# A change to a kernel

A Trainium2 kernel in raw Bass. Each change is traced through the code before it is run; then its result is given, and at the end why.

## The inputs

From the reference program:

~~~python
D_MODEL = 1024
BATCH = 1
SEQ = 512
DEPTH = 4
CHUNK = 64
N_MIXERS = 3
N_A = (DEPTH + 2) // 3
N_B = (DEPTH + 1) // 3
N_C = DEPTH // 3
EPS = 1e-6
ROPE_THETA = 500000.0
GM_BLOCK = 128
GM_HID = 2 * D_MODEL
GM_GROUPS = 8
SSD_D_INNER = 2 * D_MODEL
SSD_HEAD_DIM = 64
SSD_HEADS = SSD_D_INNER // SSD_HEAD_DIM
SSD_GROUPS = 8
SSD_STATE = 128
SSD_CONV = 4
SSD_CHUNK = 128
SSD_CONV_CH = SSD_D_INNER + 2 * SSD_GROUPS * SSD_STATE
SSD_IN = SSD_D_INNER + SSD_CONV_CH + SSD_HEADS
DSA_HEADS = 16
DSA_KV_HEADS = 4
DSA_HEAD_DIM = 64
DSA_IDX_HEADS = 8
DSA_IDX_DIM = 64
DSA_TOPK_MAX = 256
DSA_QBLOCK = 128
DSA_Q_W = DSA_HEADS * DSA_HEAD_DIM
DSA_KV_W = DSA_KV_HEADS * DSA_HEAD_DIM
DSA_QI_W = DSA_IDX_HEADS * DSA_IDX_DIM
DSA_IN = DSA_Q_W + 2 * DSA_KV_W + DSA_QI_W + DSA_IDX_DIM + DSA_IDX_HEADS
MEM_LEN = 256
XA_HEADS = 4
XA_HEAD_DIM = 128
XA_W = XA_HEADS * XA_HEAD_DIM
FFN_HID = 4 * D_MODEL
kernel_name = 'hybrid_chunk_causal_encoder'
~~~

The reference program's inputs, by name, type and shape:

~~~text
x: float32 [1, 512, 1024]
mem: float32 [1, 256, 1024]
positions: int32 [1, 512]
norm_mix: float32 [4, 1024]
gm_w_in: float32 [2, 1024, 4096]
gm_v_norm: float32 [2, 2048]
gm_w_s: float32 [2, 8, 128, 128]
gm_b_s: float32 [2, 8, 128]
gm_w_out: float32 [2, 2048, 1024]
ssd_w_in: float32 [1, 1024, 6176]
ssd_conv_w: float32 [1, 4, 4096]
ssd_conv_b: float32 [1, 4096]
ssd_dt_bias: float32 [1, 32]
ssd_a_log: float32 [1, 32]
ssd_d: float32 [1, 32]
ssd_out_norm: float32 [1, 2048]
ssd_w_out: float32 [1, 2048, 1024]
dsa_w_in: float32 [1, 1024, 2120]
dsa_q_norm: float32 [1, 64]
dsa_k_norm: float32 [1, 64]
dsa_kidx_norm: float32 [1, 64]
dsa_w_out: float32 [1, 1024, 1024]
norm_xa: float32 [4, 1024]
norm_mem: float32 [4, 1024]
xa_w_q: float32 [4, 1024, 512]
xa_w_kv: float32 [4, 1024, 1024]
xa_q_norm: float32 [4, 128]
xa_k_norm: float32 [4, 128]
xa_w_out: float32 [4, 512, 1024]
norm_ffn: float32 [4, 1024]
ffn_w_up: float32 [4, 1024, 4096]
ffn_w_down: float32 [4, 4096, 1024]
~~~

## The kernel

This version passes the check below. Parts that the changes do not touch are left out, as marked.

~~~python
from contextlib import ExitStack
import concourse.bass as bass
import numpy as np
from concourse import mybir
F32 = mybir.dt.float32
F32R = mybir.dt.float32r
I32 = mybir.dt.int32
ALU = mybir.AluOpType
ACT = mybir.ActivationFunctionType
AX = mybir.AxisListType.X
ds = bass.ds
P = 128
# ... lines 13 to 15 left out
TT = S // P
# ... lines 17 to 35 left out
TAB_DQ, TAB_DK, TAB_DI = 88, 89, 90
# ... lines 37 to 41 left out
PRB = 4
DH = 16
DI_H = 8
DSCALE = 64 ** -0.5
# ... lines 46 to 60 left out
PAR_CW, PAR_CB, PAR_A, PAR_D, PAR_G = 0, 16, 20, 36, 38
# ... lines 62 to 85 left out
def build(nc, t, out, phases):
# ... lines 87 to 103 left out
    with ExitStack() as ctx:
        top = [16512]
        def sb(name, shape, dt=F32, at=None):
            size = 4 * int(np.prod(shape[1:]))
            offset = top[0] if at is None else at
            if at is None:
                top[0] += (size + 31) // 32 * 32
            h = nc.alloc_sbuf_tensor_at(name, shape, dt, offset=offset)
            where[name] = offset
            return h
# ... lines 114 to 126 left out
        k_t = sb("k_t", [P, XH, MEM])
        v_m = sb("v_m", [P, MT, 512])
        ws_t = sb("ws_t", [P, GM_G, P], at=where["k_t"])
        bs_b = sb("bs_b", [P, GM_G, P], at=where["v_m"])
        tmp = sb("tmp", [P, 2, S])
        sq = [sb(f"sq{i}", [P, 2, S]) for i in range(2)]
        cst = sb("cst", [P, 5 * P + 8])
        tab = [sb("tab0", [P, P]), sb("tab1", [P, TAB1_ROWS]), sb("tab2", [P, P])]
        var = sb("var", [P, 16])
        rs = sb("rs", [P, 16])
        soft = sb("soft", [P, 2, 3, 4])
        rinv = sb("rinv", [P, 2, 4])
        q_scale = sb("q_scale", [P, XH, TT])
        nh16 = sb("nh16", [P, 16])
        big = top[0]
        top[0] += 65536
        a_log = sb("a_log", [P, 1])
        dt_bias = sb("dt_bias", [P, 1])
        neg_a = sb("neg_a", [P, 1])
        d_pair = sb("d_pair", [2, 16])
        d_col = sb("d_col", [P, 16])
        dta_tok = sb("dta_tok", [P, 2, TT, NHEAD])
        dec_tok = sb("dec_tok", [P, TT, NHEAD])
        cd_b = sb("cd_b", [P, TT, NHEAD])
# ... lines 151 to 156 stand in the diff
        ones = cst[:, 5 * P + 3:5 * P + 4]
        hid_hi = sb("hid_hi", [P, HT, S], F32R, at=big)
        hid_lo = sb("hid_lo", [P, HT, S], F32R, at=big + 32768)
        v_tok = sb("v_tok", [P, TT, GM_HID], at=big)
        uv_hi = sb("uv_hi", [P, TT, GM_HID], F32R, at=big)
        u_t = sb("u_t", [P, 16, S], at=big + 32768)
        uv_lo = sb("uv_lo", [P, 16, S], F32R, at=big + 32768)
        ws_raw = sb("ws_raw", [P, GM_G, P], at=big + 32768)
        square_a = sb("square_a", [P, GM_HID], at=big + 32768 + 8192)
        square_d = sb("square_d", [P, GM_HID], at=big + 32768 + 16384)
        q_raw = sb("q_raw", [P, XH, S], at=big)
        k_raw = sb("k_raw", [P, XH, MEM], at=big + 8192)
        prob = [sb(f"prob{i}", [P, TT, MEM], at=big + 12288 + 4096 * i) for i in range(2)]
        prob_t = [sb(f"prob_t{i}", [P, MT, S], at=big + 20480 + 4096 * i) for i in range(2)]
        o_hi = sb("o_hi", [P, XH, S], F32R, at=big + 28672)
        o_lo = sb("o_lo", [P, XH, S], F32R, at=big + 36864)
        y_f = sb("y_f", [P, 16, S], at=big)
        y_lo = sb("y_lo", [P, 16, S], F32R, at=big)
        y_hi = sb("y_hi", [P, 16, S], F32R, at=big + 32768)
        work = big + 32768
        xg = sb("xg", [P, 2, S], at=work)
        bc = sb("bc", [P, 2, S], at=work + 4096)
        zg = sb("zg", [P, 2, S], at=work + 8192)
        xdt = sb("xdt", [P, TT, CW], at=work + 12288)
# ... lines 181 to 193 left out
        pr_d = [sb(f"pr_d{i}", [P, S], at=big + (49152 if i < 2 else 53248) + 2048 * i) for i in range(PRB)]
# ... lines 195 to 203 left out
        pair = [ctx.enter_context(nc.psum_tensor(f"pair{i}", [P, 2, S], F32)) for i in range(2)]
# ... lines 205 to 209 left out
        w_used = sem("w_used")
        own_done = sem("own_done")
        evac = [sem("evac0"), sem("evac1")]
# ... lines 213 to 217 left out
        rs_done = sem("rs_done")
        rb_done = sem("rb_done")
# ... lines 220 to 250 left out
        (d_sq, d_sum, d_norm,
# ... lines 252 to 254 left out
         d_score, d_nb, d_exp, d_inv, d_prob,
         d_out, d_ohigh, d_olow) = [sem(x_) for x_ in (
             "d_sq", "d_sum", "d_norm", "d_rot", "d_cos", "d_rope", "d_ang", "d_sin", "d_logit", "d_relu", "d_acc",
             "d_score", "d_nb", "d_exp", "d_inv", "d_prob", "d_out", "d_ohigh", "d_olow")]
# ... lines 259 to 272 left out
        def split_high(act, n, adv=0, dmas=None):
            act.wait_ge(w_landed[n % 2], landed[n] + (8 * adv if dmas is None else dmas))
            if n >= 2 or not isinstance(adv, int):
                act.wait_ge(w_used, n - 1 + adv)
            nc.scalar.copy(w_hi[n % 2][:], stage[n % 2][:]).then_inc(w_high, 1)
        def split_low(vec, n, adv=0):
# ... lines 279 to 290 left out
        def free_pair(pe, g, adv=0):
            if g >= 2:
                pe.wait_ge(evac[g % 2], g // 2 + adv)
        def read_out(eng, g, adv=0):
            eng.wait_ge(evac[g % 2], g // 2 + 1 + adv)
# ... lines 296 to 303 left out
        def product(pe, n, g, rhs_hi, rhs_lo, adv=0, first=True, last=True, ready=None, width=CW,
# ... lines 305 to 314 left out
            if done:
                mm.then_inc(w_used, 1)
        def product_tok(pe, n, g, x_hi, x_lo, tiles, adv=0, ready=None):
# ... lines 318 to 328 left out
            mm.then_inc(w_used, 1)
        sqn, varn, dven = Tally(), Tally(), Tally()
        def norm_act_squares(act, c, x_group):
            for k in range(KT // 2):
                read_out(act, x_group + k)
                if c.sq + k >= 2:
                    act.wait_ge(sq_used, c.sq + k - 1)
                nc.scalar.activation(sq[(c.sq + k) % 2][:], x[:, 2 * k:2 * k + 2, :], ACT.Square).then_inc(sq_done, 1)
# ... lines 337 to 347 left out
        def make_var(vec, c, sums, width, scale, at=0):
            vec.wait_ge(rs_done, c.var)
            nc.vector.tensor_scalar(var[:, at:at + width], sums, scale, EPS, ALU.mult, ALU.add).then_inc(var_done, 1)
            c.var += 1
        def pool_root(pool, c, width, at=0):
            pool.wait_ge(var_done, c.var + 1)
            pool.wait_ge(rb_done, c.var)
            nc.gpsimd.tensor_tensor(rs[:, at:at + width], var[:, at:at + width], nh16[:, 0:width], ALU.pow).then_inc(rs_done, 1)
            c.var += 1
        def spread(pe, c, bank, col=0, step=1, tiles=TT, last=True, wait=True):
            if wait:
                pe.wait_ge(rs_done, c.var + 1)
            for tt in range(tiles):
                mm = nc.tensor.matmul(aux[:, bank, tt * P:(tt + 1) * P],
                                      rs[:, col + step * tt:col + step * tt + 1].broadcast_to((P, P)), ident,
                                      start=True, stop=True)
            if last:
                mm.then_inc(rb_done, 1)
                c.var += 1
        def norm_tiles(vec, c, gain, tiles):
            for kt in tiles:
                if c.hn >= 2:
                    vec.wait_ge(hn_low, c.hn - 1)
                nc.vector.scalar_tensor_tensor(tmp[:, kt % 2, :], x[:, kt, :], tab[0][:, gain + kt:gain + kt + 1],
# ... lines 372 to 391 left out
        def add_residual(vec, g, k, adv=0):
            nc.vector.tensor_tensor(x[:, ds(2 * k, 2), :], pair[g % 2][:], x[:, ds(2 * k, 2), :],
                                    ALU.add).then_inc(evac[g % 2], 1)
        def mem_norm_vec(vec, c, l):
            vec.wait_ge(mem_in, 16 * (l + 1))
            for k in range(KT):
                if c.mn >= 2:
                    vec.wait_ge(mn_low, c.mn - 1)
                nc.vector.tensor_scalar(tmp_m(k), mem_raw[:, k, :], tab[0][:, TAB_MEM + 8 * l + k:TAB_MEM + 8 * l + k + 1],
# ... lines 401 to 417 left out
        def mem_norm_pool(pool, l, u_free):
            if u_free is not None:
                pool.wait_ge(w_used, u_free)
            pool.dma_start(mem_raw[:], mem_scratch.rearrange("p (k m) -> p k m", k=KT)).then_inc(mem_in, 16)
        def load_sync(sp, ph):
# ... lines 423 to 441 left out
            for row, name in ((TAB_DQ, "dsa_q_norm"), (TAB_DK, "dsa_k_norm"), (TAB_DI, "dsa_kidx_norm")):
# ... lines 443 to 485 left out
        def load_act(act, ph, c):
            g = group0[ph]
            for k in range(KT // 2):
                read_out(act, g + 4 + k // 2)
                if k >= 2:
                    act.wait_ge(sq_used, k - 1)
                nc.scalar.activation(sq[k % 2][:, :, 0:MEM], mem_row[:, 2 * k:2 * k + 2, :], ACT.Square).then_inc(sq_done, 1)
            c.sq += KT // 2
            mem_norm_act(act, c)
        def load_vec(vec, ph, c):
            g, o = group0[ph], own0[ph]
            for k in range(0, KT, 2):
                vec.wait_ge(own_done, o + k // 2 + 1)
                nc.vector.tensor_copy(x[:, k:k + 2, :], pair[g % 2][:]).then_inc(evac[g % 2], 1)
                g += 1
            for k in range(0, KT, 4):
                vec.wait_ge(own_done, o + 4 + k // 4 + 1)
                nc.vector.tensor_copy(mem_row[:, k:k + 4, :].rearrange("p (a b) m -> p a (b m)", a=2),
                                      pair[g % 2][:]).then_inc(evac[g % 2], 1)
                g += 1
            vec.wait_ge(own_done, o + 7)
            nc.vector.tensor_copy(tab[0][:], pair[g % 2][:, 0, 0:P])
            nc.vector.tensor_copy(tab[1][:], pair[g % 2][:, 1, 0:TAB1_ROWS]).then_inc(evac[g % 2], 1)
            g += 1
            vec.wait_ge(own_done, o + 8)
            nc.vector.tensor_copy(tab[2][:], pair[g % 2][:, 0, 0:P]).then_inc(evac[g % 2], 1)
            read_out(vec, g)
            nc.vector.tensor_tensor(tab[1][:, TAB_XK:TAB_XK + DEPTH], tab[1][:, TAB_XK:TAB_XK + DEPTH],
                                    tab[1][:, TAB_XQ:TAB_XQ + DEPTH], ALU.mult).then_inc(dve, 1)
# ... lines 515 to 520 left out
            vec.wait_ge(rb_done, c.var)
# ... lines 522 to 568 left out
        def ffn_act(act, ph, l, c, x_group):
# ... lines 570 to 572 left out
            for half in range(2):
                a0 = a_base(ph) + 8 * half
                def up(i):
                    for j in range(2):
                        split_high(act, n + j + 1, 2 * i)
                        act.wait_ge(w_used, n + j + 1 + 2 * i)
                        if a0 + j > 0 or not isinstance(i, int):
                            act.wait_ge(a_low, a0 + j + 2 * i)
                        nc.scalar.activation(tmp[:], pair[(g + j) % 2][:], ACT.Relu).then_inc(evac[(g + j) % 2], 1)
# ... lines 582 to 591 left out
        def ffn_vec(vec, ph, l, c, x_group):
# ... lines 593 to 595 left out
            vec.wait_ge(rb_done, c.var)
            norm_tiles(vec, c, TAB_FFN + 8 * l, range(KT))
            n, g = unit0[ph], group0[ph]
            for half in range(2):
                a0 = a_base(ph) + 8 * half
                with vec.Fori(0, 4) as i:
                    for j in range(2):
                        split_low(vec, n + j + 1, 2 * i)
                        read_out(vec, g + j, i)
# ... lines 605 to 612 left out
                with vec.Fori(0, 2) as i:
                    for j in range(4):
                        split_low(vec, n + j + 1, 4 * i)
                        if j % 2 == 1:
                            vec.wait_ge(w_used, n + j + 1 + 4 * i)
                            if half == 1:
                                read_out(vec, g - 12 + j // 2, i)
# ... lines 620 to 636 left out
        def xattn_pe(pe, ph, l, c, x_group):
# ... lines 638 to 668 left out
            pe.wait_ge(rs_done, c.var + 1)
            for h in range(XH):
                for tt in range(MT):
                    col = XH * tt + h
                    mm = nc.tensor.matmul(aux[:, h // 2, (h % 2) * MEM + tt * P:(h % 2) * MEM + (tt + 1) * P],
                                          rs[:, col:col + 1].broadcast_to((P, P)), ident, start=True, stop=True)
            mm.then_inc(rb_done, 1)
# ... lines 676 to 680 left out
            def scores(h):
                if h == 0:
                    pe.wait_ge(kn_done, XH * (l + 1))
                if h % 2 == 0:
                    read_out(pe, g + 4 + h // 2)
# ... lines 686 to 703 left out
            def values(h):
                gg = pg + VALUED[h]
                read_out(pe, pg + TURNED[h])
# ... lines 707 to 723 left out
            for j in range(2):
                pe.wait_ge(w_low, n + 6 + j + 1)
                hi, lo = unit_w(n + j, 4, 512)
                for half in range(2):
# ... lines 728 to 735 left out
                    mm.then_inc(w_used if half else half_out, 1)
        def xattn_act(act, ph, l, c, x_group):
# ... lines 738 to 744 left out
            for j in range(2):
                read_out(act, g + j)
                act.wait_ge(sq_used, c.sq - 1)
                nc.scalar.activation(sq[c.sq % 2][:, :, 0:MEM], k_raw[:, 2 * j:2 * j + 2, :], ACT.Square).then_inc(sq_done, 1)
                c.sq += 1
            for j in range(2):
                act.wait_ge(w_used, n + 3 + j)
                nc.scalar.copy(v_m[:, :, j * CW:(j + 1) * CW], pair[(g + 2 + j) % 2][:, :, 0:CW]).then_inc(evac[(g + 2 + j) % 2], 1)
                split_high(act, n + 4 + j)
            split_high(act, n + 6)
            for j in range(2):
                read_out(act, g + 4 + j)
                act.wait_ge(sq_used, c.sq - 1)
                nc.scalar.activation(sq[c.sq % 2][:], q_raw[:, 2 * j:2 * j + 2, :], ACT.Square).then_inc(sq_done, 1)
                c.sq += 1
            split_high(act, n + 7)
            def exps(h):
# ... lines 762 to 764 left out
                for tt in range(TT):
                    nc.scalar.activation(prob[h % 2][:, tt, :], aux[:, 2 * (h % 2) + tt // 2, (tt % 2) * MEM:(tt % 2 + 1) * MEM],
                                         ACT.Exp, bias=soft[:, h % 2, 1, tt:tt + 1], scale=q_scale[:, h, tt:tt + 1],
                                         accum_out=soft[:, h % 2, 2, tt:tt + 1]).then_inc(exp_done, 1)
# ... lines 769 to 778 left out
        def xattn_vec(vec, ph, l, c, x_group):
            n, g = unit0[ph], group0[ph]
            split_low(vec, n + 1)
            vec.wait_ge(w_used, n + 1)
            nc.vector.tensor_copy(k_raw[:, 0:2, :], pair[g % 2][:, :, 0:MEM]).then_inc(evac[g % 2], 1)
# ... lines 784 to 787 left out
            vec.wait_ge(w_used, n + 2)
            nc.vector.tensor_copy(k_raw[:, 2:4, :], pair[(g + 1) % 2][:, :, 0:MEM]).then_inc(evac[(g + 1) % 2], 1)
            vec.wait_ge(rb_done, c.var)
# ... lines 791 to 798 left out
            def raw_queries(j):
                vec.wait_ge(w_used, n + 5 + j)
                nc.vector.tensor_copy(q_raw[:, 2 * j:2 * j + 2, :], pair[(g + j) % 2][:]).then_inc(evac[(g + j) % 2], 1)
            def query_scales(j):
                vec.wait_ge(rs_done, c.var)
                nc.vector.tensor_scalar(q_scale[:, 2 * j:2 * j + 2, :], rs[:, 8 * j:8 * j + 8].rearrange("p (h t) -> p h t", h=2),
                                        XSCALE, None, ALU.mult).then_inc(rb_done, 1)
# ... lines 806 to 810 left out
            vec.wait_ge(rb_done, c.var)
            for h in range(XH):
                nc.vector.scalar_tensor_tensor(k_t[:, h, :], k_raw[:, h, :], tab[1][:, TAB_XK + l:TAB_XK + l + 1],
# ... lines 814 to 819 left out
            def maxima(h):
# ... lines 821 to 826 left out
                if h % 2 == 0:
                    vec.wait_ge(rb_done, c.var)
# ... lines 829 to 839 left out
            def copy_turned(h):
                vec.wait_ge(own_done, own0[ph] + TURNED[h] + 1)
                gg = g + 6 + TURNED[h]
                nc.vector.tensor_copy(prob_t[h % 2][:], pair[gg % 2][:]).then_inc(evac[gg % 2], 1)
            def low(h):
# ... lines 845 to 848 left out
                nc.vector.tensor_copy(junk[:, h:h + 1], cst[:, 0:1]).then_inc(evac[gg % 2], 1)
# ... lines 850 to 869 left out
            for k in range(4):
                gg = g + 14 + k
                if k % 2:
                    vec.wait_ge(w_used, n + 7 + k // 2)
# ... lines 874 to 900 left out
        def gmlp_pe(pe, ph, l, j, c, x_group):
# ... lines 902 to 915 left out
            for kind, k in UM:
# ... lines 917 to 920 left out
                else:
                    if k == 0:
                        c.var += 1
                        pe.wait_ge(rb_done, c.var)
# ... lines 925 to 942 left out
        def gmlp_act(act, ph, l, j, c, x_group):
# ... lines 944 to 946 left out
            def v_step(i):
                for k in range(2):
                    split_high(act, n + k + 1, 2 * i)
                    act.wait_ge(w_used, n + k + 1 + 2 * i)
                    nc.scalar.activation(v_tok[:, :, ds((2 * i + k) * CW, CW)],
                                         pair[(g + k) % 2][:].rearrange("p a (b m) -> p (a b) m", b=2),
                                         ACT.Gelu_apprx_tanh).then_inc(evac[(g + k) % 2], 1)
            repeat(act, 4, v_step, n == 0)
            n, g = n + 8, g + 8
            read_out(act, g - 2)
            read_out(act, g - 1)
            for b in range(2):
                if b:
                    act.wait_ge(vss_a, 2 * j + b)
                nc.scalar.activation(square_a[:], v_tok[:, b, :], ACT.Square, accum_out=vss[:, b:b + 1]).then_inc(vss_a, 1)
            g += 1
            m = 0
            for q, (kind, k) in enumerate(UM):
                if kind == "u":
                    split_high(act, n + 1)
                    act.wait_ge(w_used, n + 1)
# ... lines 968 to 973 left out
                    nc.scalar.activation(u_t[:, 2 * k:2 * k + 2, :], pair[g % 2][:], ACT.Gelu_apprx_tanh).then_inc(evac[g % 2], 1)
# ... lines 975 to 984 left out
        def gmlp_vec(vec, ph, l, j, c, x_group):
# ... lines 986 to 989 left out
            vec.wait_ge(rb_done, c.var)
# ... lines 991 to 996 left out
            nc.vector.tensor_copy(ws_t[:], pair[g % 2][:].rearrange("p a (b t) -> p (a b) t", b=4)).then_inc(evac[g % 2], 1)
            read_out(vec, g)
            nc.vector.memset(ws_t[64:128, :, 0:64], 0.0).then_inc(ws_ready, 1)
            read_out(vec, g - 2)
            read_out(vec, g - 1)
# ... lines 1002 to 1010 left out
            vec.wait_ge(rs_done, c.var)
            for b in range(TT):
                ins = nc.vector.tensor_scalar(v_tok[:, b, :], v_tok[:, b, :], rs[:, b:b + 1], None, ALU.mult)
            ins.then_inc(rb_done, 1)
# ... lines 1015 to 1017 left out
            for q, (kind, k) in enumerate(UM):
# ... lines 1019 to 1024 left out
                else:
# ... lines 1026 to 1028 left out
                    for i in range(2):
# ... lines 1030 to 1033 left out
                        ins = nc.vector.scalar_tensor_tensor(
                            tmp[:, i, :].rearrange("p (b t) -> p b t", b=TT), pair[gg % 2][:, i, :].rearrange("p (b t) -> p b t", b=TT),
                            tab[1][:, gain:gain + 1], bs_b[:, k:k + 1, :].broadcast_to((P, TT, P)), ALU.mult, ALU.add)
                    ins.then_inc(evac[gg % 2], 1)
                    read_out(vec, gg)
                    read_out(vec, um_group["u", k])
# ... lines 1040 to 1046 left out
            with vec.Fori(0, 2) as i:
                for k in range(4):
                    split_low(vec, n + k + 1, 4 * i)
                    if k % 2 == 1:
                        vec.wait_ge(w_used, n + k + 1 + 4 * i)
                        add_residual(vec, g + k // 2, 2 * i + k // 2)
        def gmlp_pool(pool, ph, l, j, c):
            pool_root(pool, c, TT)
            pool.wait_ge(w_used, unit0[ph])
# ... lines 1056 to 1076 left out
        def ssd_pe(pe, ph, c, x_group):
# ... lines 1078 to 1087 left out
            mm.then_inc(w_used, 1)
# ... lines 1089 to 1098 left out
            with pe.Fori(0, SSD_G // 2) as i:
                for p in range(2):
# ... lines 1101 to 1158 left out
                    pe.wait_ge(rs_done, c.var + 1 + gv)
                    for b in range(TT):
                        mm = nc.tensor.matmul(aux[:, 2, b * P:(b + 1) * P], rs[:, b:b + 1].broadcast_to((P, P)), ident,
                                              start=True, stop=True)
                    mm.then_inc(rb_done, 1)
# ... lines 1164 to 1172 left out
        def ssd_act(act, ph, c, x_group):
# ... lines 1174 to 1178 left out
            nc.scalar.activation(dtw[96:P, 2, :], dtw[96:P, 1, :], ACT.Exp, scale=-1.0).then_inc(ssd_e, 1)
# ... lines 1180 to 1183 left out
            with act.Fori(0, SSD_G // 2) as i:
                for p in range(2):
# ... lines 1186 to 1192 left out
                    act.wait_ge(w_used, u + 1 + adv)
                    act.wait_ge(s_par, gv + 1)
                    act.wait_ge(ssd_y, 2 * gv)
                    for ct in range(2):
                        did(nc.scalar.activation(xg[:, ct, :], pair[gg % 2][:, ct, :], ACT.Identity,
                                                 bias=par[p][:, PAR_CB + ct:PAR_CB + ct + 1],
                                                 scale=par[p][:, PAR_CW + 12 + ct:PAR_CW + 12 + ct + 1]))
                    split_high(act, u + 2, adv, 64 * i)
                    read_out(act, gg, ga)
                    did(nc.scalar.activation(xg[:], xg[:], ACT.Silu))
                    act.wait_ge(w_used, u + 2 + adv)
                    act.wait_ge(own_done, o + 2 * gv)
                    for ct in range(2):
                        did(nc.scalar.activation(bc[:, ct, :], pair[(gg + 1) % 2][:, ct, :], ACT.Identity,
                                                 bias=par[p][:, PAR_CB + 2 + ct:PAR_CB + 3 + ct],
                                                 scale=par[p][:, PAR_CW + 14 + ct:PAR_CW + 15 + ct]))
                    split_high(act, u + 3, adv, 64 * i)
                    read_out(act, gg + 1, ga)
                    did(nc.scalar.activation(bc[:], bc[:], ACT.Silu))
                    act.wait_ge(w_used, u + 3 + adv)
                    nc.scalar.activation(zg[:], pair[(gg + 2) % 2][:], ACT.Silu).then_inc(evac[(gg + 2) % 2], 1)
# ... lines 1214 to 1224 left out
                    did(nc.scalar.activation(tmp[:], xg[:], ACT.Square))
# ... lines 1226 to 1234 left out
        def ssd_vec(vec, ph, c, x_group):
# ... lines 1236 to 1239 left out
            vec.wait_ge(rb_done, c.var)
# ... lines 1241 to 1249 left out
            vec.wait_ge(w_used, n + 1)
# ... lines 1251 to 1270 left out
            nc.vector.tensor_copy(scrap_d[:], cst[:, 0:1]).then_inc(evac[g % 2], 1)
# ... lines 1272 to 1279 left out
            v0 = c.dv
            with vec.Fori(0, SSD_G // 2) as i:
                for p in range(2):
                    gv, u, gg, adv, ga = 2 * i + p, n + 1 + 3 * p, g + 1 + 5 * p, 6 * i, 5 * i
                    k = 0
                    def step(ins, wait=True):
# ... lines 1286 to 1288 left out
                        if wait:
                            vec.wait_ge(dve, v0 + SSD_DVE * gv + k)
                    pr = par[p]
                    step(nc.vector.tensor_copy(pr[:, PAR_CW:PAR_CW + 16].rearrange("p (t c) -> p t c", t=4)[:, :, 0:2],
                                               tab[2][:].rearrange("p (t c) -> p t c", t=4)[:, :, ds(2 * gv, 2)]), False)
                    step(nc.vector.tensor_copy(pr[:, PAR_CW:PAR_CW + 16].rearrange("p (t c) -> p t c", t=4)[:, :, 2:4],
                                               tab[2][:].rearrange("p (t c q) -> p t c q", t=4, c=4)[:, :, 2:4, ds(gv, 1)].rearrange("p t c q -> p t (c q)")), False)
                    step(nc.vector.tensor_copy(pr[:, PAR_CB:PAR_CB + 2], tab[1][:, ds(TAB_CB + 2 * gv, 2)]), False)
                    step(nc.vector.tensor_copy(pr[:, PAR_CB + 2:PAR_CB + 3], tab[1][:, ds(TAB_CB + 16 + gv, 1)]), False)
                    step(nc.vector.tensor_copy(pr[:, PAR_CB + 3:PAR_CB + 4], tab[1][:, ds(TAB_CB + 24 + gv, 1)]), False)
                    step(nc.vector.tensor_copy(pr[:, PAR_D:PAR_D + 2], d_col[:, ds(2 * gv, 2)]), False)
                    step(nc.vector.tensor_copy(pr[:, PAR_G:PAR_G + 2], tab[1][:, ds(TAB_ON + 2 * gv, 2)]))
# ... lines 1301 to 1315 left out
                    conv(xg, pair[gg % 2], 2, 0, evac[gg % 2])
                    split_low(vec, u + 2, adv)
                    conv(bc, pair[(gg + 1) % 2], 5, 2, evac[(gg + 1) % 2])
# ... lines 1319 to 1322 left out
                    nc.vector.tensor_tensor(xdt[:].rearrange(f, r=4), px, spread64(dta_tok[:, 0, :, ds(4 * gv, 4)]),
                                            ALU.mult).then_inc(evac[(gg + 3) % 2], 1)
                    read_out(vec, gg + 3, ga)
# ... lines 1326 to 1363 left out
                    for ct in range(2):
# ... lines 1365 to 1368 left out
                        else:
                            ins.then_inc(evac[(gg + 4) % 2], 1)
                    read_out(vec, gg + 4, ga)
                    read_out(vec, gg + 2, ga)
                    nc.vector.tensor_tensor(xg[:], xg[:], zg[:], ALU.mult).then_inc(s_yz, 1)
                    vec.wait_ge(ssd_aux, a + 8)
                    vec.wait_ge(rs_done, c.var + gv)
                    nc.vector.tensor_scalar(var[:, 0:TT], aux[:, 3, 0:TT], 1.0 / CW, EPS, ALU.mult, ALU.add).then_inc(var_done, 1)
                    vec.wait_ge(rb_done, c.var + 1 + gv)
# ... lines 1378 to 1382 left out
            c.dv = v0 + SSD_DVE * SSD_G
# ... lines 1384 to 1386 left out
                if k == 0:
                    vec.wait_ge(ssd_y, 2 * SSD_G)
                nc.vector.tensor_tensor(y_lo[:, 2 * k:2 * k + 2, :], y_f[:, 2 * k:2 * k + 2, :],
                                        y_hi[:, 2 * k:2 * k + 2, :].bitcast(F32), ALU.subtract).then_inc(s_ylow, 1)
            with vec.Fori(0, 2) as i:
                for k in range(4):
                    split_low(vec, n + k + 1, 4 * i)
                    if k % 2 == 1:
                        vec.wait_ge(w_used, n + k + 1 + 4 * i)
                        add_residual(vec, g + k // 2, 2 * i + k // 2)
        def ssd_pool(pool, ph, c):
            pool_root(pool, c, TT)
            with pool.Fori(0, SSD_G // 2) as i:
                for p in range(2):
                    gv = 2 * i + p
                    for r in range(4):
                        pool.wait_ge(s_act, SSD_ACT * gv + 9 + 2 * r)
                        nc.gpsimd.tensor_tensor(cs[:, r, :], cs[:, r, :], bc[:, 1, :], ALU.mult).then_inc(s_c, 1)
                    pool.wait_ge(var_done, c.var + 1 + gv)
                    pool.wait_ge(rb_done, c.var + gv)
                    nc.gpsimd.tensor_tensor(rs[:, 0:TT], var[:, 0:TT], nh16[:, 0:TT], ALU.pow).then_inc(rs_done, 1)
            c.var += SSD_G
        STEPS = ([("qi", k, 2, None, True) for k in range(2)] + [("ki", 0, 1, TAB_DI, True)]
                 + [("q", k, 2, TAB_DQ, True) for k in range(4)] + [("k", k, 2, TAB_DK, True) for k in range(2)]
# ... lines 1411 to 1416 stand in the diff
            kind, k = STEPS[s_][0:2]
            return {"qi": qi, "ki": ki_w, "q": q_d, "k": k_d}[kind][:, 2 * k:2 * k + 2, :]
        def head_q(h):
            return slice(64 * (h % 2), 64 * (h % 2) + 64), h // 2
        def dsa_units(sp, ph):
            w, n = t["dsa_w_in"][0], unit0[ph]
            for s_, (kind, k, *_) in enumerate(STEPS):
                s = slot(n + s_)
                if kind == "ki":
                    parts = [(s[:, :, 0:64], cols(w, DSA_KI, 64)), (s[:, :, 64:P], cols(w, DSA_KI, 64)),
                             (s[:, :, P:CW], cols(w, DSA_IN - P, P))]
                elif kind == "k":
                    parts = [(s[:, :, 64 * q:64 * q + 64], cols(w, DSA_K + 64 * (2 * k + q // 2), 64)) for q in range(4)]
                else:
                    parts = [(s, cols(w, {"qi": DSA_QI, "q": 0, "v": DSA_V}[kind] + k * CW))]
                load_unit(sp, n + s_, parts)
            for k in range(4):
                load_unit(sp, n + N_STEPS + k, [(slot(n + N_STEPS + k), cols(t["dsa_w_out"][0], k * CW))])
        def dsa_pe(pe, ph, c, x_group):
            n, g, o = unit0[ph], group0[ph], own0[ph]
            norm_pe_sums(pe, c)
            spread(pe, c, 2)
            v0 = c.var
            for s_ in range(N_STEPS + 2):
                if s_ < N_STEPS:
                    ready = hn_ready(pe, ph - 1) if s_ == 0 else None
                    free_pair(pe, g + s_)
                    if STEPS[s_][0] == "v":
                        product_tok(pe, n + s_, g + s_, hn_hi, hn_lo, TT)
                    else:
                        product(pe, n + s_, g + s_, hn(hn_hi), hn(hn_lo), ready=ready)
                if s_ in NORMED:
                    k = NORMED.index(s_)
                    pe.wait_ge(d_sq, k + 1)
                    done = sum(r <= s_ - 3 for r in ROTATED)
                    if done:
                        pe.wait_ge(d_rope, done)
                    for i in range(STEPS[s_][2]):
                        for b in range(TT):
                            mm = nc.tensor.matmul(aux[:, 0, 4 * b + 2 * i:4 * b + 2 * i + 2], sq[k % 2][:, i, b * P:(b + 1) * P],
                                                  cst[:, 5 * P + 1:5 * P + 3], start=True, stop=True)
# ... lines 1458 to 1465 stand in the diff
                        pe.wait_ge(d_rope, k)
                    pe.wait_ge(var_done, v0 + sum(r <= s_ for r in NORMED))
# ... lines 1468 to 1476 stand in the diff
                        pe.wait_ge(hn_low, KT * ph)
                    for i in range(STEPS[s_ - 1][2]):
                        for b in range(TT):
                            for half in range(2):
                                col = rs[:, 4 * b + 2 * i + half:4 * b + 2 * i + half + 1].broadcast_to((P, 64))
                                mm = nc.tensor.matmul(aux[64 * half:64 * half + 64, 2 + i, b * P:(b + 1) * P], col, ident,
                                                      start=True, stop=True)
                    mm.then_inc(rb_done, 1)
            c.var += len(NORMED)
            gg = g + N_STEPS
            free_pair(pe, gg)
            for b in range(TT):
                mm = nc.tensor.transpose(pair[gg % 2][:, 0, b * P:(b + 1) * P], ki_w[:, 1, b * P:(b + 1) * P], ident)
            mm.then_inc(own_done, 1)
            pe.wait_ge(d_rope, len(ROTATED))
            k = 0
            for b in range(1, TT):
                for h in range(DI_H):
                    rows, ht = head_q(h)
                    if k >= 2:
                        pe.wait_ge(d_relu, k - 1)
                    nc.tensor.matmul(aux[:, k % 2, 0:(b + 1) * P], qi[rows, ht, b * P:(b + 1) * P], ki_w[rows, 0, 0:(b + 1) * P],
                                     start=True, stop=True).then_inc(d_logit, 1)
                    k += 1
            def scores(i):
                b, h = HEADS[i]
                rows, ht = head_q(h)
                if i >= 2:
                    pe.wait_ge(d_nb, i - 1)
                nc.tensor.matmul(aux[:, 2 + i % 2, 0:(b + 1) * P], q_d[rows, ht, b * P:(b + 1) * P], k_d[rows, h // 4, 0:(b + 1) * P],
                                 start=True, stop=True).then_inc(d_score, 1)
            def turn(i):
# ... lines 1509 to 1512 left out
                for m in range(b + 1):
                    mm = nc.tensor.transpose(pair[q % 2][:, 0, m * P:(m + 1) * P], pr_d[i % PRB][:, m * P:(m + 1) * P], ident)
                mm.then_inc(own_done, 1)
            def values(i):
                b, h = HEADS[i]
                rows, ht = head_q(h)
                read_out(pe, gg + 1 + i)
# ... lines 1520 to 1523 left out
                for m in range(b + 1):
                    mm = nc.tensor.matmul(aux[rows, (i // 2) % 2, 0:P], v_d[:, m, 64 * (h // 4):64 * (h // 4) + 64],
                                          pt_d[i % 2][:, m * P:(m + 1) * P], start=m == 0, stop=m == b)
                mm.then_inc(d_out, 1)
            for i in range(len(HEADS) + 3):
                if i < len(HEADS):
                    scores(i)
                if 2 <= i < len(HEADS) + 2:
                    turn(i - 2)
                if i >= 3:
                    values(i - 3)
            g2 = gg + 1 + len(HEADS)
            pe.wait_ge(d_olow, len(HEADS) // 2)
            for k in range(4):
                free_pair(pe, g2 + k)
                product(pe, n + N_STEPS + k, g2 + k, hn(hn_hi), hn(hn_lo))
        def dsa_act(act, ph, c, x_group):
            n, g, o = unit0[ph], group0[ph], own0[ph]
            norm_act_squares(act, c, x_group)
            norm_act_high(act, c)
            act.wait_ge(d_ang, 1)
            nc.scalar.activation(sin_t[:], ang[:, 0, :], ACT.Sin).then_inc(d_sin, 1)
            nc.scalar.activation(cos_t[:], ang[:, 1, :], ACT.Sin).then_inc(d_sin, 1)
            for s_ in range(N_STEPS):
# ... lines 1548 to 1558 stand in the diff
            k = 0
            act.wait_ge(d_rope, len(ROTATED))
            for b in range(1, TT):
                for h in range(DI_H):
                    act.wait_ge(d_logit, k + 1)
                    if k >= 2:
                        act.wait_ge(d_acc, k - 1)
                    nc.scalar.activation(tmp[:, k % 2, 0:(b + 1) * P], aux[:, k % 2, 0:(b + 1) * P], ACT.Relu).then_inc(d_relu, 1)
                    k += 1
            gg = g + N_STEPS
            def exps(i):
# ... lines 1570 to 1576 stand in the diff
                act.wait_ge(own_done, o + 2 + i)
                if i >= 2:
                    act.wait_ge(d_out, i - 1)
                nc.scalar.copy(pt_d[i % 2][:, 0:(b + 1) * P], pair[q % 2][:, 0, 0:(b + 1) * P]).then_inc(evac[q % 2], 1)
            def high(i):
                b, h = HEADS[i]
                act.wait_ge(d_out, i + 1)
                nc.scalar.copy(hn_hi[:, h // 2, b * P:(b + 1) * P], aux[:, (i // 2) % 2, 0:P]).then_inc(d_ohigh, 1)
            for i in range(len(HEADS) + 4):
                if i < len(HEADS):
                    exps(i)
                if 2 <= i < len(HEADS) + 2:
                    copy_turned(i - 2)
                if i >= 4 and i % 2 == 1:
                    high(i - 4)
            for k in range(4):
                split_high(act, n + N_STEPS + k + 1)
        def dsa_vec(vec, ph, c, x_group):
            n, g, o = unit0[ph], group0[ph], own0[ph]
            vec.wait_ge(sq_used, c.sq + KT // 2)
            c.sq += KT // 2
            make_var(vec, c, aux[:, 3, 0:TT], TT, 1.0 / D)
            vec.wait_ge(rb_done, c.var)
            norm_tiles(vec, c, TAB_MIX + 16, range(KT))
            def own(ins):
                c.dv += 1
                ins.then_inc(dve, 1)
                vec.wait_ge(dve, c.dv)
            vec.wait_ge(pos_in, 16)
            own(nc.vector.tensor_copy(ang[:, 0, :], pos_i[:]))
            own(nc.vector.tensor_scalar(ang[:, 0, :], ang[:, 0, :], cst[:, 5 * P:5 * P + 1], None, ALU.mult))
            own(nc.vector.tensor_scalar(ang[:, 1, :], ang[:, 0, :], 1 / (2 * np.pi), ROUND, ALU.mult, ALU.add))
            own(nc.vector.tensor_scalar(ang[:, 1, :], ang[:, 1, :], ROUND, None, ALU.subtract))
            for part in (TURN1, TURN2, TURN3):
                own(nc.vector.scalar_tensor_tensor(ang[:, 0, :], ang[:, 1, :], -part, ang[:, 0, :], ALU.mult, ALU.add))
            own(nc.vector.tensor_scalar(ang[:, 0, :], ang[:, 0, :], -PI, PI, ALU.max, ALU.min))
            own(nc.vector.scalar_tensor_tensor(ang[:, 1, :], ang[:, 0, :], -1.0, ang[:, 0, :], ALU.mult, ALU.max))
            nc.vector.tensor_scalar(ang[:, 1, :], ang[:, 1, :], -1.0, np.pi / 2, ALU.mult, ALU.add).then_inc(d_ang, 1)
            v0 = c.var
# ... lines 1616 to 1624 stand in the diff
                    vec.wait_ge(d_sum, k + 1)
                    if STEPS[s_][2] == 1:
                        vec.wait_ge(rs_done, c.var)
                        nc.vector.tensor_scalar(var[:, 0:16].rearrange("p (b i) -> p b i", b=TT)[:, :, 0:2],
                                                aux[:, 0, 0:16].rearrange("p (b i) -> p b i", b=TT)[:, :, 0:2],
                                                1.0 / 64, EPS, ALU.mult, ALU.add).then_inc(var_done, 1)
                        c.var += 1
                    else:
                        make_var(vec, c, aux[:, 0, 0:width], width, 1.0 / 64)
                if 2 <= s_ and STEPS[s_ - 2][4]:
                    k, m = ROTATED.index(s_ - 2), STEPS[s_ - 2][2]
                    vec.wait_ge(d_rot, k + 1)
                    if k == 0:
                        vec.wait_ge(d_sin, 2)
                    own(nc.vector.tensor_tensor(tmp[:, 0:m, :], aux[:, 0:m, :], over_tiles(sin_t, m), ALU.mult))
# ... lines 1640 to 1646 stand in the diff
                                                   aux[:, 2:2 + m, :], ALU.mult, ALU.mult).then_inc(d_norm, 1)
            gg = g + N_STEPS
            vec.wait_ge(own_done, o + 1)
            nc.vector.tensor_scalar(wi_tok[:], pair[gg % 2][:, 0, :].rearrange("p (b m) -> p b m", b=TT)[:, :, P - DI_H:P],
                                    DI_H ** -0.5 * 64 ** -0.5, None, ALU.mult).then_inc(evac[gg % 2], 1)
            read_out(vec, gg)
            own(nc.vector.memset(msk[:, 0, 0:P], 0.0))
            own(nc.vector.memset(msk[0:64, 0, 64:P], -HIDE))
            k = 0
            for b in range(1, TT):
                for h in range(DI_H):
                    vec.wait_ge(d_relu, k + 1)
                    a = msk[:, b, 0:(b + 1) * P]
                    if h == 0:
                        ins = nc.vector.tensor_scalar(a, tmp[:, k % 2, 0:(b + 1) * P], wi_tok[:, b, h:h + 1], None, ALU.mult)
                    else:
                        ins = nc.vector.scalar_tensor_tensor(a, tmp[:, k % 2, 0:(b + 1) * P], wi_tok[:, b, h:h + 1], a, ALU.mult, ALU.add)
                    ins.then_inc(d_acc, 1)
                    k += 1
                    vec.wait_ge(d_acc, k)
                own(nc.vector.memset(msk[0:64, b, (b + 1) * P - 64:(b + 1) * P], -OUT_OF_REACH))
            def top_round(b):
                a = msk[:, b, 0:(b + 1) * P]
                own(nc.vector.max(top8[:], a))
                own(nc.vector.match_replace(a, top8[:], a, -TAKEN))
            def scores(i):
                b, h = HEADS[i]
                w = (b + 1) * P
                vec.wait_ge(d_score, i + 1)
                if i >= PRB:
# ... lines 1677 to 1683 stand in the diff
            def low(i):
                b, h = HEADS[i]
                vec.wait_ge(d_ohigh, i // 2 + 1)
                nc.vector.tensor_tensor(hn_lo[:, h // 2, b * P:(b + 1) * P], aux[:, (i // 2) % 2, 0:P],
                                        hn_hi[:, h // 2, b * P:(b + 1) * P].bitcast(F32), ALU.subtract).then_inc(d_olow, 1)
            for i in range(len(HEADS) + 5):
                if i < len(HEADS):
                    scores(i)
                    b, h = HEADS[i]
                    if b + 1 < TT:
                        top_round(b + 1)
                        if h == DH - 1:
                            a = msk[:, b + 1, 0:(b + 2) * P]
                            own(nc.vector.tensor_scalar(a, a, -TAKEN, HIDE, ALU.is_equal, ALU.mult))
                            own(nc.vector.tensor_scalar(a, a, -HIDE, None, ALU.add))
                if 1 <= i <= len(HEADS):
                    inverse(i - 1)
                if i >= 5 and i % 2 == 0:
                    low(i - 5)
            g2 = gg + 1 + len(HEADS)
            for k in range(4):
                split_low(vec, n + N_STEPS + k + 1)
                vec.wait_ge(w_used, n + N_STEPS + k + 1)
                add_residual(vec, g2 + k, k)
        def dsa_pool(pool, ph, c):
            pool.wait_ge(w_used, unit0[ph])
            pool.dma_start(pos_i[:], t["positions"].broadcast_to((P, S))).then_inc(pos_in, 16)
            pool_root(pool, c, TT)
            for s_ in range(N_STEPS + 2):
                if s_ in NORMED:
                    pool_root(pool, c, 16)
                if 2 <= s_ and STEPS[s_ - 2][4]:
                    k, m = ROTATED.index(s_ - 2), STEPS[s_ - 2][2]
# ... lines 1717 to 1719 left out
                    for i in range(m):
                        ins = nc.gpsimd.tensor_tensor(made(s_ - 2)[:, i, :], made(s_ - 2)[:, i, :], cos_t[:], ALU.mult)
                    ins.then_inc(d_cos, 1)
            for i, (b, h) in enumerate(HEADS):
                pool.wait_ge(d_inv, i + 1)
                nc.gpsimd.tensor_scalar(pr_d[i % PRB][:, 0:(b + 1) * P], pr_d[i % PRB][:, 0:(b + 1) * P], soft_d[:, i % PRB, 3:4], None,
                                        ALU.mult).then_inc(d_prob, 1)
        def store_pe(pe, ph):
            g = group0[ph]
            for tt in range(TT):
                free_pair(pe, g)
                if tt == 0:
                    for k in range(4):
                        read_out(pe, g - 4 + k)
# ... lines 1734 to 1738 left out
        def store_vec(vec, ph):
            g, o = group0[ph], own0[ph]
            for tt in range(TT):
                vec.wait_ge(own_done, o + tt + 1)
                nc.vector.tensor_copy(x_tok[:, tt, :].rearrange("p (a b) -> p a b", a=2), pair[g % 2][:]).then_inc(evac[g % 2], 1)
                g += 1
        def store_sync(sp, ph):
            g = group0[ph]
            ov = out.rearrange("a (t p) d -> (a p) t d", p=P)
            for tt in range(TT):
                read_out(sp, g + tt)
# ... lines 1750 to 1758 left out
        def _(sp):
            load_sync(sp, 0)
            for ph, (kind, l) in enumerate(phases):
                if kind == "ffn":
                    ffn_units(sp, ph, l)
                elif kind == "xattn":
                    xattn_units(sp, ph, l)
                elif kind == "gmlp":
                    gmlp_units(sp, ph, l, l // 3)
                elif kind == "ssd":
                    ssd_units(sp, ph)
                elif kind == "dsa":
# ... lines 1771 to 1774 left out
        def _(pe):
            c = Counts()
            for ph, (kind, l) in enumerate(phases):
                if kind == "load":
                    load_pe(pe, ph, c)
                elif kind == "ffn":
                    ffn_pe(pe, ph, l, c, x_group(ph))
                elif kind == "xattn":
                    xattn_pe(pe, ph, l, c, x_group(ph))
                elif kind == "gmlp":
                    gmlp_pe(pe, ph, l, l // 3, c, x_group(ph))
                elif kind == "ssd":
                    ssd_pe(pe, ph, c, x_group(ph))
                elif kind == "dsa":
                    dsa_pe(pe, ph, c, x_group(ph))
                elif kind == "store":
                    store_pe(pe, ph)
        @block.scalar
        def _(act):
            c = Counts()
            for ph, (kind, l) in enumerate(phases):
# ... lines 1796 to 1798 left out
                elif kind == "ffn":
                    ffn_act(act, ph, l, c, x_group(ph))
                elif kind == "xattn":
                    xattn_act(act, ph, l, c, x_group(ph))
                elif kind == "gmlp":
                    gmlp_act(act, ph, l, l // 3, c, x_group(ph))
                elif kind == "ssd":
                    ssd_act(act, ph, c, x_group(ph))
                elif kind == "dsa":
                    dsa_act(act, ph, c, x_group(ph))
        @block.vector
        def _(vec):
            c = Counts()
            for ph, (kind, l) in enumerate(phases):
# ... lines 1813 to 1815 left out
                elif kind == "ffn":
                    ffn_vec(vec, ph, l, c, x_group(ph))
                elif kind == "xattn":
                    xattn_vec(vec, ph, l, c, x_group(ph))
                elif kind == "gmlp":
                    gmlp_vec(vec, ph, l, l // 3, c, x_group(ph))
                elif kind == "ssd":
                    ssd_vec(vec, ph, c, x_group(ph))
                elif kind == "dsa":
                    dsa_vec(vec, ph, c, x_group(ph))
                elif kind == "store":
                    store_vec(vec, ph)
        @block.gpsimd
        def _(pool):
            c = Counts()
            for ph, (kind, l) in enumerate(phases):
                if kind == "load":
                    load_pool(pool, ph, c)
                elif kind == "ffn":
                    ffn_pool(pool, ph, l, c)
                elif kind == "xattn":
                    xattn_pool(pool, ph, l, c)
                elif kind == "gmlp":
                    gmlp_pool(pool, ph, l, l // 3, c)
                elif kind == "ssd":
                    ssd_pool(pool, ph, c)
                elif kind == "dsa":
# ... lines 1843 to 1847 left out
        self.sq = self.var = self.hn = self.lo = self.mn = self.ml = self.dv = 0
# ... lines 1849 to 1870 left out
~~~

## The check

Each version is built for the chip and then run in the instruction-level simulator with its race detector on. The run must end, and the outputs must be finite and agree with the reference within bounds. A version can fail by a data race, a semaphore race, a deadlock, NaN or inf, wrong values, a read of memory that it has not written, or a refusal by the build. The simulator fills memory that was never written with NaN and refuses most reads of bytes that still belong to an earlier tile. The race detector takes semaphore waits and drains, with what follows from them, as order. Queue order serves between TensorE's matmuls and transposes, except in the row-tile case below; on another engine it does not order a compute instruction's write after an earlier compute instruction's read, whatever the distance. It also counts as data races, when nothing orders them, two engines on one PSUM bank and 32-partition quadrant, reads included; two matmuls from different row tiles of one tiling mode into one bank and quadrant; and two Pool instructions in which different Q7 cores both read or both write the same 16 partitions, the cores being counted from each operand's start partition. A wait on an engine's compute instruction covers its earlier compute instructions. Most reads of SBUF or PSUM bytes last written under another tensor's name are refused, padding included.

## Change 1, to the kernel above

~~~diff
--- before.py
+++ after.py
@@ -151,6 +151,7 @@
         par = [sb(f"par{i}", [P, 40]) for i in range(2)]
         wi_tok = sb("wi_tok", [P, TT, DI_H])
         top8 = sb("top8", [P, 8])
+        q_scale_d = sb("q_scale_d", [P, TT, DH])
         soft_d = sb("soft_d", [P, PRB, 4])
         scrap, scrap_d = sb("scrap", [P, 1]), sb("scrap_d", [P, 1])
         ident = cst[:, 0:P]
@@ -1411,6 +1412,7 @@
                  + [("v", 0, 0, None, False)])
         N_STEPS = len(STEPS)
         NORMED = [s_ for s_, st in enumerate(STEPS) if st[3] is not None]
+        SPREAD = [s_ for s_ in NORMED if STEPS[s_][0] != "q"]
         ROTATED = [s_ for s_, st in enumerate(STEPS) if st[4]]
         HEADS = [(b, h) for b in range(TT) for h in range(DH)]
         def made(s_):
@@ -1458,8 +1460,8 @@
                     mm.then_inc(d_sum, 1)
                 if STEPS[s_ - 2][4] if 2 <= s_ else False:
                     k = ROTATED.index(s_ - 2)
-                    if s_ - 2 in NORMED:
-                        pe.wait_ge(d_norm, NORMED.index(s_ - 2) + 1)
+                    if s_ - 2 in SPREAD:
+                        pe.wait_ge(d_norm, SPREAD.index(s_ - 2) + 1)
                     else:
                         read_out(pe, g + s_ - 2)
                     if k:
@@ -1468,9 +1470,9 @@
                     for i in range(STEPS[s_ - 2][2]):
                         mm = nc.tensor.matmul(aux[:, i, :], cst[:, 3 * P:4 * P], made(s_ - 2)[:, i, :], start=True, stop=True)
                     mm.then_inc(d_rot, 1)
-                if s_ - 1 in NORMED:
-                    k = NORMED.index(s_ - 1)
-                    pe.wait_ge(rs_done, v0 + k + 1)
+                if s_ - 1 in SPREAD:
+                    k = SPREAD.index(s_ - 1)
+                    pe.wait_ge(rs_done, v0 + NORMED.index(s_ - 1) + 1)
                     if k:
                         pe.wait_ge(d_norm, k)
                     else:
@@ -1548,11 +1550,16 @@
                 split_high(act, n + s_ + 1)
                 if s_ in NORMED:
                     k = NORMED.index(s_)
-                    read_out(act, g + s_)
+                    m = STEPS[s_][2]
+                    if s_ in SPREAD:
+                        read_out(act, g + s_)
+                        raw = made(s_)[:, 0:m, :]
+                    else:
+                        act.wait_ge(w_used, n + s_ + 1)
+                        raw = pair[(g + s_) % 2][:]
                     if k >= 2:
                         act.wait_ge(d_sum, k - 1)
-                    m = STEPS[s_][2]
-                    nc.scalar.activation(sq[k % 2][:, 0:m, :], made(s_)[:, 0:m, :], ACT.Square).then_inc(d_sq, 1)
+                    nc.scalar.activation(sq[k % 2][:, 0:m, :], raw, ACT.Square).then_inc(d_sq, 1)
                 if STEPS[s_][0] == "v":
                     act.wait_ge(w_used, n + s_ + 1)
                     nc.scalar.copy(v_d[:], pair[(g + s_) % 2][:].rearrange("p a (b m) -> p (a b) m", b=2)).then_inc(evac[(g + s_) % 2], 1)
@@ -1570,7 +1577,7 @@
                 b, h = HEADS[i]
                 act.wait_ge(d_nb, i + 1)
                 nc.scalar.activation(pr_d[i % PRB][:, 0:(b + 1) * P], pr_d[i % PRB][:, 0:(b + 1) * P], ACT.Exp,
-                                     bias=soft_d[:, i % PRB, 1:2], scale=DSCALE, accum_out=soft_d[:, i % PRB, 2:3]).then_inc(d_exp, 1)
+                                     bias=soft_d[:, i % PRB, 1:2], scale=q_scale_d[:, b, h:h + 1], accum_out=soft_d[:, i % PRB, 2:3]).then_inc(d_exp, 1)
             def copy_turned(i):
                 b, h = HEADS[i]
                 q = gg + 1 + i
@@ -1616,9 +1623,18 @@
             for s_ in range(N_STEPS + 2):
                 if s_ < N_STEPS:
                     split_low(vec, n + s_ + 1)
-                if s_ < N_STEPS and STEPS[s_][0] != "v":
+                if s_ < N_STEPS and STEPS[s_][0] == "q":
+                    vec.wait_ge(d_sq, NORMED.index(s_) + 1)
+                    nc.vector.tensor_scalar(made(s_), pair[(g + s_) % 2][:], tab[1][:, TAB_DQ:TAB_DQ + 1], None,
+                                            ALU.mult).then_inc(evac[(g + s_) % 2], 1)
+                elif s_ < N_STEPS and STEPS[s_][0] != "v":
                     vec.wait_ge(w_used, n + s_ + 1)
                     nc.vector.tensor_copy(made(s_), pair[(g + s_) % 2][:]).then_inc(evac[(g + s_) % 2], 1)
+                if s_ - 1 in NORMED and s_ - 1 not in SPREAD:
+                    h0 = 4 * STEPS[s_ - 1][1]
+                    vec.wait_ge(rs_done, v0 + NORMED.index(s_ - 1) + 1)
+                    nc.vector.tensor_scalar(q_scale_d[:, :, h0:h0 + 4], rs[:].rearrange("p (b j) -> p b j", b=TT), DSCALE, None,
+                                            ALU.mult).then_inc(rb_done, 1)
                 if s_ in NORMED:
                     k = NORMED.index(s_)
                     width = 16
@@ -1640,7 +1656,7 @@
                     vec.wait_ge(d_cos, k + 1)
                     nc.vector.tensor_tensor(made(s_ - 2)[:, 0:m, :], made(s_ - 2)[:, 0:m, :], tmp[:, 0:m, :], ALU.add).then_inc(d_rope, 1)
                     vec.wait_ge(d_rope, k + 1)
-                if s_ - 1 in NORMED:
+                if s_ - 1 in SPREAD:
                     k, m, gain = NORMED.index(s_ - 1), STEPS[s_ - 1][2], STEPS[s_ - 1][3]
                     vec.wait_ge(rb_done, v0 + k + 1)
                     nc.vector.scalar_tensor_tensor(made(s_ - 1)[:, 0:m, :], made(s_ - 1)[:, 0:m, :], tab[1][:, gain:gain + 1],
@@ -1677,7 +1693,8 @@
                     vec.wait_ge(own_done, o + 2 + i - PRB)
                 own(nc.vector.tensor_tensor_reduce(pr_d[i % PRB][:, 0:w], aux[:, 2 + i % 2, 0:w], msk[:, b, 0:w], 1.0, -3e38,
                                                    ALU.add, ALU.max, soft_d[:, i % PRB, 0:1]))
-                nc.vector.tensor_scalar(soft_d[:, i % PRB, 1:2], soft_d[:, i % PRB, 0:1], -DSCALE, None, ALU.mult).then_inc(d_nb, 1)
+                nc.vector.tensor_scalar(soft_d[:, i % PRB, 1:2], soft_d[:, i % PRB, 0:1], q_scale_d[:, b, h:h + 1], -1.0,
+                                        ALU.mult, ALU.mult).then_inc(d_nb, 1)
             def inverse(i):
                 vec.wait_ge(d_exp, i + 1)
                 nc.vector.reciprocal(soft_d[:, i % PRB, 3:4], soft_d[:, i % PRB, 2:3]).then_inc(d_inv, 1)
~~~

### Trace

1. Hunks in order.
 - Allocation: `q_scale_d` [P, 4, 16] F32, 256 bytes per partition.
 - `SPREAD`: the normed steps other than kind "q".
 - PE rotation: the `d_norm` threshold is indexed in `SPREAD`; q steps use `read_out`.
 - PE spread into `aux` banks 2 and 3: only for `SPREAD`; waits on `rs_done`, `d_norm`.
 - ACT squares: q steps read `pair[(g + s_) % 2]` directly.
 - ACT exp: `scale` becomes `q_scale_d[:, b, h:h + 1]`.
 - DVE evacuation of q: multiplies by the gain after `d_sq`; a new instruction writes `q_scale_d` and increments `rb_done`.
 - DVE norm with `d_norm`: only for `SPREAD`.
 - DVE bias: uses `q_scale_d` and -1.0.

2. Step numbers. `STEPS` is qi 0,1; ki 2; q 3..6; k 7,8; v 9. `NORMED` = [2..8], `SPREAD` = [2,7,8], `ROTATED` = [0..8]. `d_norm` now reaches 3 rather than 7. PE waits at rotation: s_=4 waits 1, s_=9 waits 2, s_=10 waits 3. DVE raises them at the ends of its steps 3, 8 and 9. Each is raised before PE needs it, provided that DVE reaches those steps, which step 5 follows.

3. Are `aux` banks 2 and 3 free at each spread? For ki, k=0 keeps the `hn_low` wait. For s=7, k=1 waits `d_norm` 1, the read of the ki spread. For s=8, k=2 waits `d_norm` 2. No q spread lies between. Closed.

4. Does a second producer of `rb_done` make a semaphore race? Counts above v0: PE at s_=3 makes 1. DVE's first `q_scale_d` write (s_=4) waits `rs_done` v0+2. That comes from Pool's root of step 3, which waits `rb_done` v0+1, so PE's increment precedes it. DVE makes 2, 3, 4, 5 at s_=4..7. Pool's root of step 7 waits `rb_done` v0+5, and PE's spread at s_=8 waits `rs_done` v0+6 before making 6. PE makes 7 at s_=9, after Pool's root of step 8 waited for 6. Every increment is ordered after the previous one, and DVE's waits `v0 + k + 1` fall on 1, 6 and 7 with k=0, 5, 6. The keeping of `NORMED.index` there is right, since the q steps still count. Closed.

5. Can the new waits close a cycle? DVE step 3: the evacuation waits `d_sq` 2. ACT step 3 needs `w_used` n+4, PE's product 3, with k=1 and so no `d_sum` wait. `make_var` then waits `rs_done` v0+1, from Pool step 2. PE step 3 sums, waits `var_done` v0+2, rotates step 1, spreads ki. DVE rotates step 1 and norms ki with `rb_done` v0+1.
 Step 4: ACT's k=2 waits `d_sum` 1, from PE step 2. DVE evacuates after `d_sq` 3, then waits `rs_done` v0+2; Pool needs `var_done` v0+2 and `rb_done` v0+1, both given. DVE raises `rb_done` to v0+2 and then makes variance 3. Pool's root of step 4 needs exactly those. PE's rotation at s_=4 needs `var_done` v0+3, given. DVE and Pool then do step 2's rotation.
 Step 8: Pool's root of step 8 waits `rb_done` v0+6 and stands in front of its cosine for step 6. PE reaches the spread of step 7 after `var_done` v0+7, `d_rope` 6 (DVE step 7), `rs_done` v0+6 and `d_norm` 1. None of these needs that cosine. DVE makes variance 7 before waiting on the cosine. Step 7 likewise has DVE scale step 6 before `make_var`. No cycle. The last q scale is at s_=7, inside the range. The three lines before Pool's cosine are left out; the diff does not touch them.

6. PSUM pair access. ACT's square waits `w_used` n+s_+1, so the product is complete. DVE's read waits `d_sq`, that square's increment: `vec.wait_ge(d_sq, NORMED.index(s_) + 1)`. PE's reuse two steps on waits on DVE's `evac`, so both reads are behind it. ACT and DVE never share the bank at once. The square's input [P, 2, S] and `m`=2 match its output, and `sq[k % 2]` still waits `d_sum` k-1. Closed.

7. Does PE read `made` at rotation after its only write? q is now written by the evacuation and not rewritten by the norm. `read_out(pe, g + s_ - 2)` waits on that evacuation. The matmul into `aux` 0 and 1 still waits `d_rope` k and the variance wait frees bank 0 from the sums. DVE's final add waits `d_cos`. Closed for the printed lines.

8. `rs` lifetime. Pool writes all 16 columns for the q root; DVE reads after `rs_done`; Pool's next root waits for DVE's `rb_done`. For step 7 it waits v0+5, the read of step 6's `rs`. Overwrite and read are ordered. `var` is rewritten only after an `rs_done` wait.

9. `q_scale_d` readers. The four writes use h0 = 0, 4, 8, 12 and cover all heads and blocks. DVE reads it later as a scalar, and the Trainium skill's Vector page says a same-engine read after write is not safe by the flush alone. A wait exists: at s_=8 DVE waits `rb_done` v0+6, which cannot be met without all four writes' increments (2 to 5). ACT reads after `d_nb` i+1, on a DVE instruction issued after that wait. Ordered, and written under its own name first.

10. Layout. The sums fill column 4b+2i+half with partition = token in block b. `rs` split as "(b j)" gives j = 2i+half. `head_q` puts head h at rows of h%2 and tile h//2, so tile 2k+i and half mean h = 4k+2i+half = h0+j. The score tile's partitions are the query tokens of block b, so a [P,1] scale at `[b, h]` is the right factor for each row.

11. Arithmetic. The square is of raw q, as before. The gain is applied before the rotation, as before; the root is one number per head and token, so it commutes with the rotation and the dot product. Exp receives scale·(score + mask) − scale·max, with scale = DSCALE·rs, positive. The bias instruction gives max·scale·(−1), and its input max is behind `own`. The mask is now weighted by rs: selected entries add 0, hidden ones −HIDE·rs/8. HIDE's value is left out; a small one or a very small root would matter, but nothing printed shows either. Unmasked entries are exact up to rounding.

12. Operand legality. DVE `tensor_scalar` takes one PSUM input and an SBUF [P,1] scalar and writes SBUF; an AP scalar with an immediate is one pointer operand. ACTIVATE accepts [128,1] scale and bias pointers together, and xattn's exps already use both. The q-scale copy has 4x4 on both sides. Growth is 256 bytes; the total cannot be formed from the printed lines.

13. Weighing. No fault is found. The riskiest new access is the shared `rb_done` with the scale read of `rs`; it is closed by Pool's `rb_done` wait in `pool_root` and, for later reads, by DVE's wait on v0+6. Residual doubt lies in HIDE's size and the omitted Pool lines. Forecast: the version passes.

Verdict before the run: it passes the check (chance of passing: 89 in 100).

### Result

The version passed the check.

## Why change 1 passed

A near version deadlocked:

~~~text
DeadlockException: Deadlock detected!
simulate(): machine quiescent with 40 timeline(s) still parked — deadlock:
  core 0 I-12512: parked on SemWait { wait: SyncWait { sync_type: semaphore, id: 104, ant_name: Some("w_used"), wait_mode: sem_ge_imm, wait_value: Some(144), wait_reg: None }, receive_overhead_ns: 4 }
  core 0 I-15721: parked on SemWait { wait: SyncWait { sync_type: semaphore, id: 165, ant_name: Some("d_cos"), wait_mode: sem_ge_imm, wait_value: Some(3), wait_reg: None }, receive_overhead_ns: 7 }
[cut]
~~~

From that version to this one:

~~~diff
--- before.py
+++ after.py
@@ -1631,4 +1631,9 @@
                     vec.wait_ge(w_used, n + s_ + 1)
                     nc.vector.tensor_copy(made(s_), pair[(g + s_) % 2][:]).then_inc(evac[(g + s_) % 2], 1)
+                if s_ - 1 in NORMED and s_ - 1 not in SPREAD:
+                    h0 = 4 * STEPS[s_ - 1][1]
+                    vec.wait_ge(rs_done, v0 + NORMED.index(s_ - 1) + 1)
+                    nc.vector.tensor_scalar(q_scale_d[:, :, h0:h0 + 4], rs[:].rearrange("p (b j) -> p b j", b=TT), DSCALE, None,
+                                            ALU.mult).then_inc(rb_done, 1)
                 if s_ in NORMED:
                     k = NORMED.index(s_)
@@ -1652,9 +1657,4 @@
                     nc.vector.tensor_tensor(made(s_ - 2)[:, 0:m, :], made(s_ - 2)[:, 0:m, :], tmp[:, 0:m, :], ALU.add).then_inc(d_rope, 1)
                     vec.wait_ge(d_rope, k + 1)
-                if s_ - 1 in NORMED and s_ - 1 not in SPREAD:
-                    h0 = 4 * STEPS[s_ - 1][1]
-                    vec.wait_ge(rs_done, v0 + NORMED.index(s_ - 1) + 1)
-                    nc.vector.tensor_scalar(q_scale_d[:, :, h0:h0 + 4], rs[:].rearrange("p (b j) -> p b j", b=TT), DSCALE, None,
-                                            ALU.mult).then_inc(rb_done, 1)
                 if s_ - 1 in SPREAD:
                     k, m, gain = NORMED.index(s_ - 1), STEPS[s_ - 1][2], STEPS[s_ - 1][3]
~~~

The fragile point is where DVE issues the `q_scale_d` instruction, since it also supplies `rb_done`.

At `s_` = 4 Pool runs `pool_root` before its cosine for step 2. That root waits for `var_done` v0+3 and `rb_done` v0+2. Only DVE's scaling of step 3 supplies v0+2. DVE's rotation of step 2 then waits `vec.wait_ge(d_cos, k + 1)`, which is 3.

In this version the block opening `if s_ - 1 in NORMED and s_ - 1 not in SPREAD:` stands before both `make_var` and that rotation. Its `rs_done` v0+2 wait is met by Pool's previous root, so both of Pool's needs arrive before DVE waits for the cosine.

The near version put the same block after the rotation. DVE then waited for `d_cos` 3, while Pool's root, ahead of that cosine, waited for `rb_done` v0+2 from the block behind DVE's wait. The message shows I-15721 parked on `d_cos` with value 3, which fits this cycle. Pool's parked wait is cut from the message, so that half is derived from the code. I-12512 on `w_used` 144 is likely downstream.

The deciding rule comes from the code: each engine's stream stops at an unmet wait, so an increment must not stand behind a wait that depends on it.

On a chip. No chip run of this version is shown, and a pass in the simulator leaves that open.

The trace in hindsight. The forecast was right. Step 5 decided it: it placed "DVE raises `rb_done` to v0+2 and then makes variance 3" before the cosine wait, and found that Pool's root needs exactly those two. The recount agrees. Step 4's chain also holds: PE makes 1, DVE 2 to 5, PE 6 and 7.

Steps 5 and 7 rested partly on the left-out lines before Pool's cosine, and step 11 on the unprinted `HIDE`. The pass settles those doubts for the checked inputs, as well as the space total left open in step 12.

To carry over. When a semaphore increment moves to another engine, place it before every wait there that depends on a third engine's later instruction, and check that third engine's own order, here `pool_root` ahead of the cosine, at the first trip where the moved increment and that wait both occur.
